# A change to a kernel

A Trainium2 kernel in Tile. Each change is traced through the code before it is run; then its result is given, and at the end why.

## The inputs

From the reference program:

~~~python
D_MODEL = 1024
BATCH = 1
SEQ = 4096
DEPTH = 1
D_MIX = D_MODEL
HEAD_DIM = 64
N_HEADS = 8
N_KV_HEADS = 2
Q_PER_KV = N_HEADS // N_KV_HEADS
D_ATTN = N_HEADS * HEAD_DIM
D_KV = N_KV_HEADS * HEAD_DIM
WINDOW = 128
BLOCK = 128
N_GM_GROUPS = 8
GM_GROUP_DIM = 64
D_GM = N_GM_GROUPS * GM_GROUP_DIM
CHUNK = 128
D_IN = D_ATTN + 2 * D_KV + D_ATTN + 3 * D_GM
EPS = 1e-6
NEG_INF = -1e30
kernel_name = "hymba_style_bidir_attn_gmlp_hybrid"
_first_inputs = setup_inputs
_narrow_inputs = setup_inputs
_drawn_inputs = setup_inputs
def setup_inputs(seed: int = 0) -> dict:
    key = jax.random.key(seed)
    ks = jax.random.split(key, 12)
    f32 = jnp.float32
    x = jax.random.normal(ks[0], (BATCH, SEQ, D_MODEL), f32)
    c = jax.random.normal(ks[1], (BATCH, D_MODEL), f32)
    w_ada = jax.random.normal(ks[2], (DEPTH, D_MODEL, 3 * D_MODEL), f32) * D_MODEL ** -0.5
    b_ada = jax.random.normal(ks[3], (DEPTH, 3 * D_MODEL), f32) * 0.02
    norm_gain = 1.0 + 0.01 * jax.random.normal(ks[4], (DEPTH, D_MODEL), f32)
    w_in = jax.random.normal(ks[5], (DEPTH, D_MODEL, D_IN), f32) * D_MODEL ** -0.5
    q_gain = 1.0 + 0.01 * jax.random.normal(ks[6], (DEPTH, HEAD_DIM), f32)
    k_gain = 1.0 + 0.01 * jax.random.normal(ks[7], (DEPTH, HEAD_DIM), f32)
    sink = jax.random.normal(ks[8], (DEPTH, N_HEADS), f32) * 0.5
    w_s = jax.random.normal(ks[9], (DEPTH, N_GM_GROUPS, CHUNK, CHUNK), f32) * (0.5 * CHUNK ** -0.5)
    b_s = 1.0 + 0.01 * jax.random.normal(ks[10], (DEPTH, N_GM_GROUPS, CHUNK), f32)
    w_out = jax.random.normal(ks[11], (DEPTH, D_MIX, D_MODEL), f32) * D_MIX ** -0.5
    return {"x": x, "c": c, "w_ada": w_ada, "b_ada": b_ada, "norm_gain": norm_gain,
            "w_in": w_in, "q_gain": q_gain, "k_gain": k_gain, "sink": sink,
            "w_s": w_s, "b_s": b_s, "w_out": w_out}
def setup_inputs(seed=0):
    import zlib
    import numpy as np
    out = dict(_first_inputs(seed))
    spreads = {}
    factors = {'norm_gain': 8.0, 'q_gain': 8.0, 'k_gain': 8.0, 'sink': 8.0, 'b_s': 8.0}
    for name, (base, spread) in spreads.items():
        noise = np.random.default_rng([zlib.crc32(name.encode()), seed]).standard_normal(out[name].shape)
        drawn = base * np.exp(spread * noise) if base else spread * noise
        out[name] = __import__('jax').numpy.asarray(drawn.astype(out[name].dtype))
    for name, factor in factors.items():
        out[name] = (out[name] * factor).astype(out[name].dtype)
    return out
def setup_inputs(seed=0):
    out = dict(_narrow_inputs(seed))
    wider = {'norm_gain': 3.51, 'q_gain': 6.61, 'k_gain': 7.17, 'b_s': 6.65}
    for name, times in wider.items():
        mean = out[name].mean()
        out[name] = (mean + times * (out[name] - mean)).astype(out[name].dtype)
    return out
def setup_inputs(seed=0):
    import zlib
    import numpy as np
    out = dict(_drawn_inputs(seed))
    spreads = {}
    factors = {}
    for name, (base, spread) in spreads.items():
        noise = np.random.default_rng([zlib.crc32(name.encode()), seed]).standard_normal(out[name].shape)
        drawn = base * np.exp(spread * noise) if base else spread * noise
        out[name] = __import__('jax').numpy.asarray(drawn.astype(out[name].dtype))
    for name, factor in factors.items():
        out[name] = (out[name] * factor).astype(out[name].dtype)
    return out
~~~

## The kernel

This version passes the check below. Parts that the changes do not touch are left out, as marked.

~~~python
import math
from contextlib import ExitStack
import concourse.bass as bass
import concourse.tile as tile
from concourse import mybir
from concourse.masks import make_identity
F32 = mybir.dt.float32
F32R = mybir.dt.float32r
AF = mybir.ActivationFunctionType
ALU = mybir.AluOpType
AX = mybir.AxisListType
PSUM = bass.MemoryType.PSUM
DRAM = bass.MemoryType.DRAM
P = 128
S = 4096
D = 1024
KC = D // P
NB = S // P
NH = 8
NKV = 2
QPK = NH // NKV
HD = 64
NG = 8
DA = NH * HD
DKV = NKV * HD
DG = NG * HD
C1 = 2 * DA + 2 * DKV
C2 = 3 * DG
EPS = 1e-6
MASKED = -1e34
TUNE = dict(pin0=4, pin1=4, pinx=1, pinb=1, sqb=2, gfb=3, pk=3, pq=0, pg=0, bg0=4, vm=[[], ["v0", "v1", "g0", "g1",
# ... lines 32 to 35 left out
def body(tc, x, xT, c, cT, w_adaT, b_adaT, w_gate, b_gate, ngT, w_in, q_gain, k_gain, sink, wsT, bsT, w_out, out):
    nc = tc.nc
    V, A, G, T = nc.vector, nc.scalar, nc.gpsimd, nc.tensor
    ctx = ExitStack()
    const = ctx.enter_context(tc.tile_pool(name="const", bufs=1))
    dram = ctx.enter_context(tc.tile_pool(name="dram", bufs=1, space=DRAM))
    yT = [[dram.tile([P, 4, P], F32, name=f"yT{b}_{h}") for h in range(2)] for b in range(NB)]
    chained = [False]
    def pe(ins):
        if chained[0]:
            tc.keep_in_program_order(ins)
    def mm(ps, lhsT, rhs, start, stop):
        pe(T.matmul(ps, lhsT, rhs, start=start, stop=stop))
    def tr(ps, src):
        pe(T.transpose(ps, src, ident))
    def flat(t):
        return t.rearrange("p a b -> p (a b)")
    ident = const.tile([P, P], F32, name="ident")
    ones = const.tile([P, P], F32, name="ones")
    mhalf = const.tile([P, 16], F32, name="mhalf")
    rstd = const.tile([P, NB], F32, name="rstd")
    gcol = const.tile([P, KC], F32, name="gcol")
    shift = const.tile([P, KC], F32, name="shift")
    scol = const.tile([P, KC], F32, name="scol")
    scolg = const.tile([P, KC], F32, name="scolg")
    bada = const.tile([P, 2, KC], F32, name="bada")
    ng = const.tile([P, KC], F32, name="ng")
    bias2 = const.tile([P, C2], F32, name="bias2")
    def rsqrt_mean(dst, src, n, width):
        V.tensor_scalar(dst, src, 1.0 / n, EPS, ALU.mult, ALU.add)
        G.tensor_tensor(dst, dst, mhalf[:, :width], ALU.pow)
    def proj_ops(ps, n, xh, xl, wh, wl, c0, first=True, last=True):
        def one(k, j):
            l, r = ((xh, wh), (xh, wl), (xl, wh))[j]
            mm(ps[:, :n], l[k] if isinstance(l, list) else l[:, k], r[k][:, c0 : c0 + n], first and k == 0 and j == 0, last and k == KC - 1 and j == 2)
        return [[(lambda k=k, j=j: one(k, j)) for j in range(3)] for k in range(KC)]
    def split_x(pool, xr, b, eng, bufs=2, pin=False):
        xh = pool.tile([P, KC, P], F32R, tag="xh", name=f"xh{b}", bufs=bufs)
        xl = pool.tile([P, KC, P], F32R, tag="xl", name=f"xl{b}", bufs=bufs)
        A.copy(xh, xr)
        ins = eng.tensor_tensor(xl, xr, xh.bitcast(F32), ALU.subtract)
        if pin:
            tc.keep_in_program_order(ins)
        return xh, xl
    def load_xT(pool, b, bufs=2, tail=False):
        t = pool.tile([P, KC, P], F32, tag="xraw", name=f"xraw{b}" + "v" * tail, bufs=bufs)
        nc.sync.dma_start(t, xT[b])
        return t
    ps_mm, ps_s, ps_t, ps_o = (
        ctx.enter_context(tc.tile_pool(name=f"ps_{t}", bufs=2, space=PSUM)) for t in ("mm", "s", "t", "o")
    )
    turn = [0]
    def bank(kinds, name):
        t = kinds[turn[0] % len(kinds)]
        turn[0] += 1
        pool = {"m": ps_mm, "s": ps_s, "t": ps_t, "o": ps_o}[t]
        return pool.tile([P, 512], F32, tag="mm" if t == "m" else t, name=name)
    p1 = ExitStack()
    base = ctx.enter_context(tc.tile_pool(name="base", bufs=1))
    right = ExitStack()
    wr = right.enter_context(tc.tile_pool(name="w1", bufs=1, side="right"))
    CA = DA + 2 * DKV
    w1h, w1l, wgh, wgl = [], [], [], []
    for k in range(KC):
        w1h.append(wr.tile([P, CA], F32R, name=f"w1h{k}"))
        w1l.append(wr.tile([P, CA], F32R, name=f"w1l{k}"))
    for k in range(KC):
        wgh.append(base.tile([P, DA], F32R, tag=f"h{k}", name=f"wgh{k}"))
        wgl.append(base.tile([P, DA], F32R, tag=f"l{k}", name=f"wgl{k}"))
    bias1 = base.tile([P, C1], F32, tag="bias1", name="bias1")
    ap = base
    cp = p1.enter_context(tc.tile_pool(name="c1", bufs=1))
    negd = cp.tile([P, 3, 3, P], F32, name="negd")
    pow2 = cp.tile([P, NH + NKV], F32, name="pow2")
    kgain = cp.tile([P, HD], F32, name="kgain")
    nsink = cp.tile([P, NH], F32, name="nsink")
    sinkb = cp.tile([P, NH], F32, name="sinkb")
    kT = [[cp.tile([P, 3, P], F32R, name=f"kT{j}_{i}") for i in range(2)] for j in range(NKV)]
# ... lines 114 to 116 left out
    NS = 3
    LAG = 3
    def load1(b):
        d = blk.setdefault(b, {})
        d["xr"] = load_xT(ap, b)
        load_tok(b)
    def load_tok(b, pool=None):
        d = blk[b]
        xt = (pool or ap).tile([P, D], F32, tag="xtok", name=f"xtok{b}", bufs=1)
        ins = nc.sync.dma_start(xt, x[b * P : (b + 1) * P])
        if b >= NS and TUNE["pinx"]:
            tc.keep_in_program_order(ins)
        d["xt"] = xt
    def stats1(b):
        xt = blk[b]["xt"]
        A.activation(xt, xt, AF.Square, accum_out=rstd[:, b : b + 1])
        rsqrt_mean(rstd[:, b : b + 1], rstd[:, b : b + 1], D, 1)
    def split1(b):
        blk[b]["xh"], blk[b]["xl"] = split_x(ap, blk[b]["xr"], b, G, pin=TUNE["pin0"] <= b <= TUNE["pin1"])
    def post(b, n, ps):
        {"k": post_kv, "q": post_q, "g": post_g}[n](b, ps)
    def main1(b, n, ps, done):
        w, wh, wl, c0, cost = {
            "k": (2 * DKV, w1h, w1l, DA, 109),
            "q": (DA, w1h, w1l, 0, 216),
            "g": (DA, wgh, wgl, 0, 216),
        }[n]
        fs = [f for kk in proj_ops(ps, w, blk[b]["xh"], blk[b]["xl"], wh, wl, c0) for f in kk]
        if done:
            last = fs[-1]
            fs[-1] = lambda: (last(), done(b, n, ps))
        return [(cost, f) for f in fs]
    def mains1(i):
        parts = []
        if NS <= i < NB:
            parts = [(i, n) for n in TUNE["order"]]
        if i == NB - 1:
            parts.remove((i, "g"))
        if i == NB:
            parts = [(NB - 1, "g")]
        if i >= NB:
            parts += [(f, "f") for f in TUNE["vm"][i - NB]]
        ops = []
        for b, n in parts:
            if n == "f":
                ops += main_f(b)
            else:
                ps = ps_mm.tile([P, 512], F32, tag="mm", name=f"p{n}{b}")
                ops += main1(b, n, ps, post)
        return ops
    NC = 4
    xs, w2, vfs, gfs = {}, {}, {}, {}
    raws2, n_split, sqs = {}, {"x": 0, "v": 0, "g": 0}, []
    fill = [f for part in TUNE["vm"] for f in part]
    last_use = {int(f[1]): n for n, f in enumerate(fill)}
    def load_v(b):
        if b < NC:
            raws2[b] = load_xT(base, b, tail=True)
    def split_v(b):
        while n_split["x"] < NC and (n_split["x"] < 2 or last_use[n_split["x"] - 2] < b):
            n = n_split["x"]
            xs[n] = split_x(base, raws2[n], f"{n}v", G)
            n_split["x"] += 1
            load_v(n + 2)
    def split_wf(n, upto):
        while n_split[n] < min(upto, KC // 2):
            n_split[n] += 1
            split_w2(n, n_split[n] - 1)
    def evac_v(b, ps):
        vfs[b] = vr.tile([P, NG, HD], F32, tag="vf", name=f"vf{b}", bufs=NC)
        V.scalar_tensor_tensor(flat(vfs[b]), ps, rstd[:, b : b + 1], bias2[:, DG : 2 * DG], ALU.mult, ALU.add)
    def evac_g(b, ps):
        if b < 2:
            gfs[b] = base.tile([P, DG], F32, tag="bgw", name=f"gfm{b}", bufs=2)
        else:
            if b == 2:
                t = base.tile([P, D], F32, tag="xtok", name="gfm23", bufs=1)
                gfs[2], gfs[3] = t[:, :DG], t[:, DG:]
        V.scalar_tensor_tensor(gfs[b], ps, rstd[:, b : b + 1], bias2[:, 2 * DG :], ALU.mult, ALU.add)
    def norm_v(b, sq):
        vf = vfs[b]
        A.activation(sq, vf, AF.Square)
        ss = base.tile([P, NG], F32, tag="ssv", name=f"ssv{b}", bufs=4)
        V.tensor_reduce(ss, sq, axis=AX.X, op=ALU.add)
        rsqrt_mean(ss, ss, HD, NG)
        V.tensor_mul(vf, vf, ss.unsqueeze(2).to_broadcast([P, NG, HD]))
    def fill_norm(b):
        if not sqs:
            sqs.append(base.tile([P, C1], F32, tag="bias1", name="sqs"))
        norm_v(b, sqs[0][:, (b % 2) * DG : (b % 2 + 1) * DG].rearrange("p (g d) -> p g d", g=NG))
    def main_f(f):
        n, b = f[0], int(f[1])
        ps = ps_mm.tile([P, 512], F32, tag="mm", name=f"p{n}2_{b}")
        box = {}
        def start():
            split_v(fill.index(f))
            split_wf(n, KC)
            box["f"] = [q for kk in proj_ops(ps, DG, *xs[b], *w2[n], 0) for q in kk]
        def end():
            if n == "v":
                evac_v(b, ps)
                if TUNE["vn"]:
                    fill_norm(b)
            else:
                evac_g(b, ps)
            split_v(fill.index(f) + 1)
        ops = [(0, start)] + [(216, lambda n=n: box["f"][n]()) for n in range(3 * KC)]
        return ops + [(0, end)]
    with tc.tile_pool(name="start", bufs=1) as st:
        scb = st.tile([P, D], F32, name="scb")
        qgain = st.tile([P, HD], F32, name="qgain")
# ... lines 228 to 232 left out
        G.memset(pow2[:, NH:], 1.0)
        nc.sync.dma_start(scb, c.to_broadcast([P, D]))
        A.activation(scb, scb, AF.Silu)
        nc.sync.dma_start(scolg, cT)
        A.activation(scolg, scolg, AF.Silu)
        nc.sync.dma_start(bada, b_adaT)
        nc.sync.dma_start(ng, ngT)
        V.tensor_scalar_add(bada[:, 1], bada[:, 1], 1.0)
        def ada_col(part, k, dst):
            w = st.tile([P, D], F32, tag="wada", name=f"wada{part}_{k}", bufs=4)
            r0 = part * D + k * P
            nc.sync.dma_start(w, w_adaT[r0 : r0 + P])
            V.tensor_tensor_reduce(w, w, scb, 1.0, 0.0, ALU.mult, ALU.add, dst[:, k : k + 1])
        pss = {}
        for p, t, names in ((ps_mm, "mm", ("pkk",)), (ps_s, "s", ("q0", "q1")), (ps_t, "t", ("g0", "g1")), (ps_o, "o", ("pk2", "q2"))):
            for n in names:
                pss[n] = p.tile([P, 512], F32, tag=t, name=f"start_{n}")
# ... lines 250 to 254 left out
        def start_x(b):
# ... lines 256 to 258 left out
            else:
                xh, xl = [], []
                for i in range(2):
                    t = [base.tile([P, KC // 2, P], (F32, F32R, F32R)[j], tag=("ph", "ph", "pl")[j], name=f"x2{i}{j}", bufs=4)
# ... lines 263 to 270 left out
                proj_ops(pss[b, n], w, blk[b]["xh"], blk[b]["xl"], wh, wl, c0, n != "k" or b != 1, n != "k" or b != 0)
# ... lines 272 to 274 left out
        def masks():
            tmp = st.tile([P, D], F32, tag="xtok", name="tmp", bufs=1)
# ... lines 277 to 290 left out
        def bias_step(k):
            ada_col(0, k, shift)
            sk, (raw, rawg) = shift[:, k : k + 1], raws[k]
            V.tensor_add(sk, sk, bada[:, 0, k : k + 1])
            if k == 0:
                V.tensor_scalar_mul(bias1[:, :CA], raw, sk)
                A.activation(bias1[:, CA:], rawg, AF.Copy, scale=sk)
            else:
                V.scalar_tensor_tensor(bias1[:, :CA], raw, sk, bias1[:, :CA], ALU.mult, ALU.add)
                t = base.tile([P, 2, DA], F32, tag="qT", name=f"tb{k}", bufs=2)[:, 0]
                A.activation(t, rawg, AF.Copy, scale=sk)
                G.tensor_tensor(bias1[:, CA:], bias1[:, CA:], t, ALU.add)
        xr0 = None
        def scale_step(k):
# ... lines 305 to 308 left out
            raw = st.tile([P, CA], F32, tag="raw", name=f"w1raw{k}", bufs=4)
            tag, bufs = ("th", 1) if k % 4 == 3 else ("gf", 3)
            rawg = base.tile([P, DA], F32, tag=tag, name=f"wgraw{k}", bufs=bufs)
# ... lines 312 to 321 left out
        for k in range(KC):
# ... lines 323 to 326 left out
            t = base.tile([P, DA], F32, tag="qf", name=f"tg{k}", bufs=2)
# ... lines 328 to 358 left out
    hq = p1.enter_context(tc.tile_pool(name="q1", bufs=1, reuse_waits="tile"))
    hp = p1.enter_context(tc.tile_pool(name="h1", bufs=2, reuse_waits="tile"))
    def alloc_qk(b):
        d = blk[b]
        if "ss" not in d:
            d["ss"] = hp.tile([P, NH + NKV], F32, tag="ss", name=f"ss{b}")
            d["sq"] = hq.tile([P, NH + NKV, HD], F32, tag="sq", name=f"sq{b}", bufs=TUNE["sqb"])
    def post_kv(b, pk):
# ... lines 367 to 369 left out
        kvf = hq.tile([P, 2, NKV, HD], F32, tag="kvf", name=f"kvf{b}", bufs=2)
# ... lines 371 to 376 left out
        vs = hp.tile([P, NKV, 2, HD], F32R, tag="vs", name=f"vs{b}", bufs=5)
# ... lines 378 to 385 left out
    def post_q(b, pq):
        d = blk[b]
        rs = rstd[:, b : b + 1]
        qf = base.tile([P, NH, HD], F32, tag="qf", name=f"qf{b}", bufs=2)
        V.scalar_tensor_tensor(flat(qf), pq, rs, bias1[:, :DA], ALU.mult, ALU.add)
        d["q"] = qf
        alloc_qk(b)
        A.activation(d["sq"][:, :NH], qf, AF.Square)
        d["done"] = d.get("done", 0) + 1
        if d["done"] == 2:
            norm_qk(b)
    def rnorm(b, c0, c1):
        sq, ss = blk[b]["sq"][:, c0:c1], blk[b]["ss"][:, c0:c1]
        V.tensor_reduce(ss, sq, axis=AX.X, op=ALU.add)
        rsqrt_mean(ss, ss, HD, c1 - c0)
        if c0 == 0:
            V.tensor_mul(ss, ss, pow2[:, c0:c1])
    def norm_qk(b):
        d = blk[b]
        if b >= TUNE["ksplit"]:
            rnorm(b, 0, NH + NKV)
            norm_k(b)
        else:
            rnorm(b, 0, NH)
        norm_q(b)
    def norm_k(b):
        d = blk[b]
        ss, k = d["ss"], d["k"]
        E = G if b < TUNE["pk"] else V
        E.tensor_mul(k, k, ss[:, NH:].unsqueeze(2).to_broadcast([P, NKV, HD]))
        E.tensor_mul(k, k, kgain.unsqueeze(1).to_broadcast([P, NKV, HD]))
    def norm_q(b):
        d = blk[b]
        ss, qf = d["ss"], d["q"]
        E1 = V if TUNE["qeng"] == "V" and b >= TUNE["pq"] else G
        E1.tensor_mul(qf, qf, ss[:, :NH].unsqueeze(2).to_broadcast([P, NH, HD]))
    def post_g(b, pg):
        gf = base.tile([P, DA], F32, tag="gf", name=f"gf{b}", bufs=TUNE["gfb"])
        V.scalar_tensor_tensor(gf, pg, rstd[:, b : b + 1], bias1[:, DA + 2 * DKV :], ALU.mult, ALU.add)
        blk[b]["gf"] = gf
    def tr_k(b):
        pt = ps_t.tile([P, P], F32, tag="t", name=f"pkT{b}")
        tr(pt, flat(blk[b]["k"]))
        for j in range(NKV):
            src = pt[j * HD : (j + 1) * HD]
            hi, lo = (t[:, b % 3] for t in kT[j])
            A.copy(hi[:HD], src)
            A.copy(hi[HD:], src)
            V.tensor_tensor(lo[:HD], src, hi[:HD].bitcast(F32), ALU.subtract)
    def tr_q(b):
        d = blk[b]
        d["qT"] = base.tile([P, NH, P], F32R, tag="qT", name=f"qT{b}", bufs=2)
        qf = flat(d["q"])
        pt = ps_s.tile([P, 4, P], F32, tag="s", name=f"pqT{b}")
        for i in range(4):
            tr(pt[:, i], qf[:, i * P : (i + 1) * P])
        for e in range(2):
            src = pt[e * HD : (e + 1) * HD]
            hi, lo = d["qT"][:HD, e::2], d["qT"][HD:, e::2]
            A.copy(hi, src)
            V.tensor_tensor(lo, src, hi.bitcast(F32), ALU.subtract)
    def slots(b):
        by = {(b + r) % 3: b + r for r in (-1, 0, 1) if 0 <= b + r < NB}
        s = sorted(by)
        assert s[-1] - s[0] + 1 == len(s)
        return by, s[0], s[-1] + 1
    def silu1(bs):
        for b in bs:
            g = blk[b]["gf"]
            t = base.tile([P, DA], F32, tag="th", name=f"th{b}", bufs=1)
            A.activation(t, g, AF.Tanh, scale=0.5)
            if b < TUNE["pg"]:
                G.tensor_scalar(t, t, 1.0, 1.0, ALU.add, ALU.mult)
                G.tensor_tensor(g, g, t, ALU.mult)
            else:
                V.scalar_tensor_tensor(g, t, 1.0, g, ALU.add, ALU.mult)
    def qk(b, h):
        d = blk[b]
        j, i = divmod(h, QPK)
        _, s0, s1 = slots(b)
        if i == 0:
            d["m", j] = hp.tile([P, QPK], F32, tag="mx", name=f"mx{b}_{j}")
            d["pr", j] = []
            d["den", j] = hp.tile([P, QPK], F32, tag="den", name=f"den{b}_{j}")
        m = d["m", j]
        pss = ps_s.tile([P, 3, P], F32, tag="s", name=f"s{b}_{h}")
        for a in range(2):
            mm(pss[:, s0:s1], d["qT"][:, h], kT[j][a][:, s0:s1], a == 0, a == 1)
        t = hp.tile([P, 3, P], F32, tag="pr", name=f"pr{b}_{h}", bufs=8)
# ... lines 475 to 478 left out
        A.activation(t, t, AF.Exp, bias=m[:, i : i + 1], scale=-1.0, accum_out=d["den", j][:, i : i + 1])
        if i == QPK - 1:
            softmax(b, j)
    def softmax(b, j):
        d = blk[b]
        _, s0, s1 = slots(b)
        m = d["m", j]
        den = d["den", j]
        es = hp.tile([P, QPK], F32, tag="es", name=f"es{b}_{j}")
# ... lines 488 to 494 left out
    def pt_(b, j, a):
        d = blk[b]
        pt = ps_t.tile([P, QPK, P], F32, tag="t", name=f"pT{b}_{j}_{a}")
        for i in range(QPK):
            tr(pt[:, i], d["pr", j][i][:, a])
        ph = base.tile([P, QPK, P], F32R, tag="ph", name=f"ph{b}_{j}_{a}", bufs=4)
        pl = base.tile([P, QPK, P], F32R, tag="pl", name=f"pl{b}_{j}_{a}", bufs=4)
        A.copy(ph, pt)
        V.tensor_tensor(pl, pt, ph.bitcast(F32), ALU.subtract)
        d["p", j, a] = ph, pl
    def pv_(b, j, a):
        d = blk[b]
        by, s0, s1 = slots(b)
        if a == s0:
            d["po", j] = ps_o.tile([P, QPK, P], F32, tag="o", name=f"po{b}_{j}")
        po = d["po", j]
        lhs = flat(blk[by[a]]["vs"][:, j])
        ph, pl = d["p", j, a]
        mm(po, lhs, ph, a == s0, False)
        mm(po, lhs, pl, False, a == s1 - 1)
        if a == s1 - 1:
            if j == 0:
                d["y"] = hp.tile([P, 4, P], F32, tag="y", name=f"y{b}")
            lo = hp.tile([HD, QPK, P], F32, tag="lo", name=f"lo{b}_{j}", bufs=1)
# ... lines 519 to 521 left out
    def finish1(b):
        d = blk[b]
        V.tensor_tensor(d["y"], d["y"], d["pg"], ALU.mult)
        (nc.scalar if b == NB - 1 else nc.sync).dma_start(yT[b][0], d["y"])
    def tr_g(b):
        d = blk[b]
        pt = ps_s.tile([P, 4, P], F32, tag="s", name=f"gT{b}")
        for i in range(4):
            tr(pt[:, i], d["gf"][:, i * P : (i + 1) * P])
        d["pg"] = pt
    def bg_bias2(n):
# ... lines 533 to 536 left out
        w = ap.tile([P, 512], F32, tag="bgw", name=f"bgw{n}", bufs=2)
# ... lines 538 to 545 left out
    def end_bias2(t):
        acc = bias2[:, 512 * t : 512 * t + 512]
        pb = ps_t.tile([P, 512], F32, tag="t", name=f"pb2_{t}")
        mm(pb, ones, acc, True, True)
        A.copy(acc, pb)
    def sides1(i):
        s = []
        def add(pos, f):
            s.append((pos, len(s), f))
# ... lines 555 to 566 left out
        if 0 <= a < NB:
# ... lines 568 to 573 left out
            seq = [(j, q) for j in range(NKV) for q in range(s0, s1)]
            for n, (j, q) in enumerate(seq):
                add(TUNE["pt0"] + TUNE["ptd"] * n, lambda j=j, q=q: pt_(a, j, q))
                add(TUNE["pt0"] + TUNE["ptd"] * n + TUNE["pvlag"], lambda j=j, q=q: pv_(a, j, q))
            add(TUNE["trg"], lambda: tr_g(a))
            add(max(TUNE["fin"], TUNE["pt0"] + TUNE["ptd"] * 5 + TUNE["pvlag"] + 0.001), lambda: finish1(a))
        if i == NB - 1:
            add(0.3, load_w2)
            add(0.31, load_w2)
            add(0.4, lambda: load_v(0))
            add(0.41, lambda: load_v(1))
        if i == NB:
            add(TUNE["vx"], lambda: split_v(0))
            for m in range(KC // 2):
                add(TUNE["wv0"] + TUNE["wvd"] * m, lambda m=m: split_wf("v", m + 1))
        for m in range(KC // 2):
            pos = TUNE["wg0"] + TUNE["wgd"] * m
            if i == NB + int(pos):
                add(pos % 1, lambda m=m: split_wf("g", m + 1))
        if i <= NB:
            add(TUNE["trk"], lambda: tr_k(i - 1))
            add(TUNE["trq"], lambda: tr_q(i - 1))
        return sorted(s, key=lambda t: t[:2])
    def run_iter(i):
        side = sides1(i)
        ops = mains1(i)
        total = sum(cst for cst, _ in ops)
        t = 0
        for cst, f in ops:
            while side and side[0][0] * total <= t:
                side.pop(0)[2]()
            f()
            t += cst
        for _, _, f in side:
            f()
    def end_bias1(c0, w):
        pb = ps_mm.tile([P, 512], F32, tag="mm", name=f"pb1_{c0}")
        mm(pb[:, :w], ones, bias1[:, c0 : c0 + w], True, True)
        A.copy(bias1[:, c0 : c0 + w], pb[:, :w])
    post(0, "k", pss[0, "k"])
    post(1, "k", pss[1, "k"])
# ... lines 615 to 617 left out
    pss[2, "g"] = ps_mm.tile([P, 512], F32, tag="mm", name="pg2")
    for kk in proj_ops(pss[2, "g"], DA, blk[2]["xh"], blk[2]["xl"], wgh, wgl, 0):
        for f in kk:
            f()
    for n, b in TUNE["sb"]:
# ... lines 623 to 627 left out
    for b in range(2):
        tr_k(b)
        tr_q(b)
    vr = None
    c2 = {"u": 0, "v": DG, "g": 2 * DG}
    def halves(name):
        out = []
        for i, t in enumerate(("qf", "qf", "gf", "th", "qT", "qT", "gf", "ph", "pl", "ph", "pl", "ph", "pl", "ph")):
            n = {"qf": 2, "gf": 3, "th": 1, "qT": 2, "ph": 4, "pl": 4}[t]
            if t == "qT":
                q = base.tile([P, 2, 512], F32R, tag=t, name=f"{name}{i}", bufs=n)
                out += [q[:, 0], q[:, 1]]
            else:
                out.append(base.tile([P, 512], F32R, tag=t, name=f"{name}{i}", bufs=n))
        return out
    def alloc_w2(pool, n):
        if n == "u":
            ts = halves("w2u")
            w2[n] = ts[::2], ts[1::2]
        else:
            w2[n] = [[pool.tile([P, DG], F32R, tag=f"{t}{k}", name=f"w2{n}{t}{k}") for k in range(KC)] for t in "hl"]
    pending = [(n, k2) for n in "vgu" for k2 in range(KC // 2)]
    loaded = {}
    def load_w2():
        if not pending:
            return
        n, k2 = pending.pop(0)
        c0 = C1 + c2[n]
        name = f"w2raw{n}{k2}"
        if (n, k2) == ("v", 1):
            raw = []
            for j in range(2):
                raw.append(base.tile([P, DG], F32, tag="bgw", name=f"{name}_{j}", bufs=2))
                nc.sync.dma_start(raw[j], w_in[(2 * k2 + j) * P : (2 * k2 + j + 1) * P, c0 : c0 + DG])
        else:
            if (n, k2) == ("v", 0):
                t = base.tile([P, D], F32, tag="xtok", name=name, bufs=1).rearrange("p (k c) -> p k c", k=2)
            else:
                t = vr.tile([P, 2, DG], F32, tag="raw2", name=name, bufs=3)
            raw = [t[:, j] for j in range(2)]
            src = w_in[2 * k2 * P : (2 * k2 + 2) * P, c0 : c0 + DG]
            nc.sync.dma_start(t, src.rearrange("(k p) c -> p k c", p=P))
        loaded[n, k2] = raw
    def split_w2(n, k2):
        raw = loaded.pop((n, k2))
        for j in range(2):
            k = 2 * k2 + j
            gk = gcol[:, k : k + 1]
            h, l = w2[n][0][k], w2[n][1][k]
            r = raw[j]
            if j == 0:
                V.tensor_scalar_mul(h, r, gk)
                V.scalar_tensor_tensor(l, r, gk, h.bitcast(F32), ALU.mult, ALU.subtract)
            else:
                G.tensor_scalar(r, r, gk, 1.0, ALU.mult, ALU.mult)
                A.copy(h, r)
                G.tensor_tensor(l, r, h.bitcast(F32), ALU.subtract)
        load_w2()
    for i in range(NS, NB + LAG):
        chained[0] = TUNE["ch0"] < i < NB + TUNE["unch"]
        run_iter(i)
        if i == NB - 1:
            right.close()
            vr = right.enter_context(tc.tile_pool(name="w2v", bufs=1, side="right", reuse_waits="tile"))
            alloc_w2(vr, "v")
            alloc_w2(base, "g")
            for _ in range(3):
                load_w2()
    chained[0] = False
    p1.close()
    p2 = ExitStack()
    alloc_w2(base, "u")
    hp = p2.enter_context(tc.tile_pool(name="h2", bufs=2, reuse_waits="tile"))
    ybuf = [base.tile([P, 512], F32, tag="gf", name="ybuf0", bufs=3), base.tile([P, 512], F32, tag="pl", name="ybuf1", bufs=4)]
    ybuf.append(hp.tile([P, 512], F32, name="ybuf2", bufs=1))
    gate = None
    nx = [0]
    def split2(b):
        nx[0] += 1
        xs[b] = split_x(base, load_xT(base, b), b, V if nx[0] < 3 else G)
    def proj2(b, n):
        ps = bank("mo" if b >= NC else "m", f"p{n}2_{b}")
        for kk in proj_ops(ps, DG, *xs[b], *w2[n], 0):
            for f in kk:
                f()
        return ps
    def hl_v(b, vh, vl):
        c = b % NC
        vf = vfs.pop(b)
        A.copy(vh[:, :, c], vf)
        V.tensor_tensor(vl[:, :, c], vf, vh[:, :, c].bitcast(F32), ALU.subtract)
    def gmlp_v(b, vh, vl):
        evac_v(b, proj2(b, "v"))
        sq = base.tile([P, D], F32, tag="xtok", name=f"sqv{b}", bufs=1)
        norm_v(b, sq[:, :DG].rearrange("p (g d) -> p g d", g=NG))
        hl_v(b, vh, vl)
    def gmlp_u(b, ug):
        c = b % NC
        pu = proj2(b, "u")
        V.scalar_tensor_tensor(ug[:, c], pu, rstd[:, b : b + 1], bias2[:, :DG], ALU.mult, ALU.add)
        V.tensor_mul(ug[:, c], ug[:, c], gfs.pop(b))
    def gmlp_gu(b, ug):
        pg = proj2(b, "g")
        gf = base.tile([P, DG], F32, tag="bgw", name=f"gfm{b}", bufs=2)
        V.scalar_tensor_tensor(gf, pg, rstd[:, b : b + 1], bias2[:, 2 * DG :], ALU.mult, ALU.add)
        A.activation(gf, gf, AF.Silu)
        gfs[b] = gf
        gmlp_u(b, ug)
    def gmlp_mix(b0, vh, vl, ug):
        for g2 in range(NG // 2):
            ps = ps_s.tile([P, 2, NC * HD], F32, tag="s", name=f"sv{b0}_{g2}")
            for gi in range(2):
                g = 2 * g2 + gi
                for i, (l, r) in enumerate(((wsh, vh), (wsh, vl), (wsl, vh))):
                    mm(ps[:, gi], l[:, g], flat(r[:, g]), i == 0, i == 2)
            for gi in range(2):
                g = 2 * g2 + gi
                dst = ug[:, :, g * HD : (g + 1) * HD]
                V.scalar_tensor_tensor(dst, ps[:, gi].rearrange("p (c e) -> p c e", c=NC), bs[:, g : g + 1], dst,
                                       ALU.add, ALU.mult)
        for c in range(NC):
            pt = ps_t.tile([P, 4, P], F32, tag="t", name=f"yT{b0}_{c}")
            for i in range(4):
                tr(pt[:, i], ug[:, c, i * P : (i + 1) * P])
            y = ybuf[(b0 + c) % 3]
            A.copy(y, flat(pt))
            nc.scalar.dma_start(yT[b0 + c][1], y.rearrange("p (a b) -> p a b", a=4))
    def bg_gate(k):
        nonlocal gate
        if k == 0:
            gate = base.tile([P, C1], F32, tag="bias1", name="gate")[:, :D]
        w = vr.tile([P, D], F32, tag="raw2", name=f"wg{k}", bufs=3)
        nc.sync.dma_start(w, w_gate[k * P : (k + 1) * P])
        if k == 0:
            V.tensor_scalar_mul(gate, w, scolg[:, 0:1])
        else:
            V.scalar_tensor_tensor(gate, w, scolg[:, k : k + 1], gate, ALU.mult, ALU.add)
    def end_gate():
        w = vr.tile([P, D], F32, tag="raw2", name="bgate", bufs=3)
        nc.sync.dma_start(w, b_gate.to_broadcast([P, D]))
        for i in range(2):
            cs = slice(i * 512, (i + 1) * 512)
            ps = ps_t.tile([P, 512], F32, tag="t", name=f"gps{i}")
            mm(ps, ones, gate[:, cs], True, True)
            V.tensor_tensor(gate[:, cs], ps, w[:, cs], ALU.add)
    woraw, woh2 = {}, []
    wo = [None] * KC
    def load_wo(k):
        woraw[k] = vr.tile([P, D], F32, tag="raw2", name=f"woraw{k}", bufs=3)
        nc.sync.dma_start(woraw[k], w_out[k * P : (k + 1) * P])
        (V if k < 6 else G).tensor_mul(woraw[k], woraw[k], gate)
    def split_wo(k):
        raw = woraw[k]
        if k < KC // 2:
            wo[k] = [[base.tile([P, 512], F32R, tag=f"{t}{2 * k + i}", name=f"wo{t}{k}_{i}") for i in range(2)] for t in "hl"]
        else:
            if not woh2:
                woh2.extend(halves("wo"))
            t = woh2[4 * k - 16 : 4 * k - 12]
            wo[k] = [t[:2], t[2:]]
        for i in range(2):
            r = raw[:, i * 512 : (i + 1) * 512]
            h, l = wo[k][0][i], wo[k][1][i]
            A.copy(h, r)
            V.tensor_tensor(l, r, h.bitcast(F32), ALU.subtract)
    wsh = hp.tile([P, NG, P], F32R, name="wsh", bufs=1)
    wsl = hp.tile([P, NG, P], F32R, name="wsl", bufs=1)
    bs = hp.tile([P, NG], F32, name="bs", bufs=1)
    for b0 in range(0, NB, NC):
        vh = hp.tile([P, NG, NC, HD], F32R, tag="vh", name=f"vh{b0}", bufs=1)
        vl = hp.tile([P, NG, NC, HD], F32R, tag="vl", name=f"vl{b0}", bufs=1)
        ug = hp.tile([P, NC, DG], F32, tag="ug", name=f"ug{b0}", bufs=2)
        if b0 == 0:
            for m in range(KC // 2):
                split_w2("u", m)
            for b in range(NC):
                A.activation(gfs[b], gfs[b], AF.Silu)
            for b in range(NC):
                if not TUNE["vn"]:
                    fill_norm(b)
                hl_v(b, vh, vl)
            wsr = vr.tile([P, D], F32, tag="raw2", name="wsr", bufs=3)
            wsr3 = wsr.rearrange("p (g t) -> p g t", g=NG)
            nc.sync.dma_start(wsr3, wsT)
            nc.sync.dma_start(bs, bsT)
            A.copy(wsh, wsr3)
            G.tensor_tensor(wsl, wsr3, wsh.bitcast(F32), ALU.subtract)
            steps = [("u", b) for b in (2, 3, 0, 1)]
        else:
            steps = [(n, b) for b in range(b0, b0 + NC) for n in "vg"]
        steps.append(("v", b0 + NC))
        for (n, b), (_, nb) in zip(steps[:-1], steps[1:]):
            if nb != b and nb < NB and (n, b) != ("u", 2):
                split2(nb)
            if n == "v":
                gmlp_v(b, vh, vl)
                continue
# ... lines 825 to 832 left out
            if NB - 2 <= b:
                load_wo(b - (NB - 2))
        gmlp_mix(b0, vh, vl, ug)
    p2.close()
    p3 = ExitStack()
    hp = p3.enter_context(tc.tile_pool(name="h3", bufs=1, reuse_waits="tile"))
    xp = p3.enter_context(tc.tile_pool(name="x3", bufs=4, reuse_waits="tile"))
    ld = {}
    def y_tile(b, dt, tag, name):
        pool, bufs = (base, 2) if b % 3 < 2 else (hp, 1)
        return pool.tile([P, KC, P], dt, tag=tag, name=f"{name}{b}", bufs=bufs)
    def load3(b):
        yr = y_tile(b, F32, "xraw", "yr")
        for h in range(2):
            nc.sync.dma_start(yr[:, 4 * h : 4 * h + 4], yT[b][h])
        xt = xp.tile([P, D], F32, tag="xt3", name=f"xt3_{b}")
        nc.sync.dma_start(xt, x[b * P : (b + 1) * P])
        ld[b] = yr, xt
    def split3(b):
        yr, _ = ld[b]
        yh, yl = y_tile(b, F32R, "xh", "yh"), y_tile(b, F32R, "xl", "yl")
        A.copy(yh, yr)
        V.tensor_tensor(yl, yr, yh.bitcast(F32), ALU.subtract)
        return yh, yl
    woh = [[None] * KC for _ in range(2)]
    wol = [[None] * KC for _ in range(2)]
    def out_block(b, group, i):
        _, xt = ld[b]
        V.tensor_tensor(xt[:, i * 512 : (i + 1) * 512], group, xt[:, i * 512 : (i + 1) * 512], ALU.add)
        nc.sync.dma_start(out[b * P : (b + 1) * P, i * 512 : (i + 1) * 512], xt[:, i * 512 : (i + 1) * 512])
    NF = 1
    first = []
    for b in range(NF):
        load3(b)
    for k in range(KC):
        split_wo(k)
        if k + 2 < KC:
            load_wo(k + 2)
        for i in range(2):
            woh[i][k], wol[i][k] = wo[k][0][i], wo[k][1][i]
        if k == 0:
            for b in range(NF):
                yh, yl = split3(b)
                for i in range(2):
                    ps = bank("most", f"po3_{b}_{i}")
                    first.append((b, i, ps, proj_ops(ps, 512, yh, yl, woh[i], wol[i], 0)))
        for _, _, _, g in first:
            for f in g[k]:
                f()
    for b, i, ps, _ in first:
        out_block(b, ps, i)
    for b in range(NF, NB):
        load3(b)
        yh, yl = split3(b)
        for i in range(2):
            ps = bank("most", f"po3_{b}_{i}")
            for kk in proj_ops(ps, 512, yh, yl, woh[i], wol[i], 0):
                for f in kk:
                    f()
            out_block(b, ps, i)
    p3.close()
    right.close()
    ctx.close()
def kernel(x, c, w_ada, b_ada, norm_gain, w_in, q_gain, k_gain, sink, w_s, b_s, w_out):
# ... lines 897 to 899 left out
    def cols(a, n):
        return np.ascontiguousarray(np.asarray(a).reshape(n, KC, P).transpose(2, 0, 1))
    x = np.asarray(x).reshape(S, D)
    w_ada = np.asarray(w_ada).reshape(D, 3 * D)
    b_ada = np.asarray(b_ada).reshape(3, D)
    arrays = {
        "x": np.ascontiguousarray(x),
        "xT": np.ascontiguousarray(x.reshape(NB, P, KC, P).transpose(0, 3, 2, 1)),
        "c": np.ascontiguousarray(np.asarray(c).reshape(1, D)),
        "cT": cols(c, 1).reshape(P, KC),
# ... lines 910 to 913 left out
        "ngT": cols(norm_gain, 1).reshape(P, KC),
        "w_in": np.ascontiguousarray(np.asarray(w_in).reshape(D, C1 + C2)),
        "q_gain": np.ascontiguousarray(np.asarray(q_gain).reshape(1, HD)),
        "k_gain": np.ascontiguousarray(np.asarray(k_gain).reshape(1, HD)),
        "sink": np.ascontiguousarray(np.asarray(sink).reshape(1, NH)),
        "wsT": np.ascontiguousarray(np.asarray(w_s).reshape(NG, P, P).transpose(2, 0, 1)),
        "bsT": np.ascontiguousarray(np.asarray(b_s).reshape(NG, P).T),
        "w_out": np.ascontiguousarray(np.asarray(w_out).reshape(D, D)),
    }
    nc = bacc.Bacc("TRN2", target_bir_lowering=False, num_devices=1)
    args = [
        nc.dram_tensor(n, a.shape, mybir.dt.from_np(a.dtype), kind="ExternalInput").ap() for n, a in arrays.items()
    ]
    args.append(nc.dram_tensor("out", (S, D), F32, kind="ExternalOutput").ap())
    with tile.TileContext(nc) as tc:
        body(tc, *args)
    r = run_bass_kernel_spmd(nc, [arrays], core_ids=[0])
    return r.results[0]["out"].reshape(1, S, D)
~~~

## The check

Each version is built for the chip and then run in the instruction-level simulator with its race detector on. The run must end, and the outputs must be finite and agree with the reference within bounds. A version can fail by a data race, a semaphore race, a deadlock, NaN or inf, wrong values, a read of memory that it has not written, or a refusal by the build. The simulator fills memory that was never written with NaN and refuses most reads of bytes that still belong to an earlier tile. Tile gives a tile its slot at its first write; tiles of one tag take their slots in the order in which the code first writes them, while other ready work may be reordered; a deadlock over slots is found when the kernel is built. The race detector takes semaphore waits and drains, with what follows from them, as order. Queue order serves between TensorE's matmuls and transposes, except in the row-tile case below; on another engine it does not order a compute instruction's write after an earlier compute instruction's read, whatever the distance. It also counts as data races, when nothing orders them, two engines on one PSUM bank and 32-partition quadrant, reads included; two matmuls from different row tiles of one tiling mode into one bank and quadrant; and two Pool instructions in which different Q7 cores both read or both write the same 16 partitions, the cores being counted from each operand's start partition. A wait on an engine's compute instruction covers its earlier compute instructions. Most reads of SBUF or PSUM bytes last written under another tensor's name are refused, padding included.

## Change 1, to the kernel above

~~~diff
--- before.py
+++ after.py
@@ -40,6 +40,7 @@
     const = ctx.enter_context(tc.tile_pool(name="const", bufs=1))
     dram = ctx.enter_context(tc.tile_pool(name="dram", bufs=1, space=DRAM))
     yT = [[dram.tile([P, 4, P], F32, name=f"yT{b}_{h}") for h in range(2)] for b in range(NB)]
+    wB = {m: dram.tile([P, KC // 2, 512], F32, name=f"wB_{m}") for m in ("B11", "T2", "T3", "T1", "B21", "B22", "T4")}
     chained = [False]
     def pe(ins):
         if chained[0]:
@@ -770,26 +771,146 @@
             ps = ps_t.tile([P, 512], F32, tag="t", name=f"gps{i}")
             mm(ps, ones, gate[:, cs], True, True)
             V.tensor_tensor(gate[:, cs], ps, w[:, cs], ALU.add)
-    woraw, woh2 = {}, []
-    wo = [None] * KC
-    def load_wo(k):
-        woraw[k] = vr.tile([P, D], F32, tag="raw2", name=f"woraw{k}", bufs=3)
-        nc.sync.dma_start(woraw[k], w_out[k * P : (k + 1) * P])
-        (V if k < 6 else G).tensor_mul(woraw[k], woraw[k], gate)
-    def split_wo(k):
-        raw = woraw[k]
-        if k < KC // 2:
-            wo[k] = [[base.tile([P, 512], F32R, tag=f"{t}{2 * k + i}", name=f"wo{t}{k}_{i}") for i in range(2)] for t in "hl"]
-        else:
-            if not woh2:
-                woh2.extend(halves("wo"))
-            t = woh2[4 * k - 16 : 4 * k - 12]
-            wo[k] = [t[:2], t[2:]]
+    chunk = {}
+    def wo_rows(k):
+        chunk["r"] = []
+        for kk in (k, k + KC // 2):
+            t = vr.tile([P, D], F32, tag="raw2", name=f"woraw{kk}", bufs=3)
+            nc.sync.dma_start(t, w_out[kk * P : (kk + 1) * P])
+            V.tensor_mul(t, t, gate)
+            chunk["r"].append(t)
+    def wo_sums(k):
+        ra, rb = chunk["r"]
+        t = vr.tile([P, D], F32, tag="raw2", name=f"wosum{k}", bufs=3)
+        b11, b12, b21, b22 = ra[:, :512], ra[:, 512:], rb[:, :512], rb[:, 512:]
+        t1, t2 = t[:, :512], t[:, 512:]
+        V.tensor_tensor(t1, b12, b11, ALU.subtract)
+        V.tensor_tensor(t2, b22, t1, ALU.subtract)
+        V.tensor_tensor(b12, b22, b12, ALU.subtract)
+        for m, src in (("B11", b11), ("T1", t1), ("T2", t2), ("T3", b12), ("B21", b21), ("B22", b22)):
+            nc.sync.dma_start(wB[m][:, k], src)
+        chunk["t4"] = (b21, t2)
+    def wo_last(k):
+        b21, t2 = chunk["t4"]
+        V.tensor_tensor(b21, b21, t2, ALU.subtract)
+        nc.sync.dma_start(wB["T4"][:, k], b21)
+    SUMS = ("S1", "S2", "S3", "S4")
+    ORDER = (("A11", "B11", "X"), ("S2", "T2", "Y"), ("S3", "T3", "Z"), ("S1", "T1", "Y"), ("A12", "B21", "X"),
+             ("S4", "B22", "Y"), ("A22", "T4", "Z"))
+    NP = NB // 2
+    wts, staged, raw3, opnd, sums3, xt3, banks, part = {}, {}, {}, {}, {}, {}, {}, {}
+    def stage_w(m, i, pool, tag, bufs):
+        t = pool.tile([P, 2, 512], F32, tag=tag, name=f"st{m}_{i}", bufs=bufs)
+        nc.sync.dma_start(t, wB[m][:, 2 * i : 2 * i + 2])
+        staged[m, i] = t
+    def split_wm(m, i, eng=None):
+        t = staged.pop((m, i))
+        for j in range(2):
+            h, l = (wts[m][a][2 * i + j] for a in range(2))
+            A.copy(h, t[:, j])
+            (eng or V).tensor_tensor(l, t[:, j], h.bitcast(F32), ALU.subtract)
+    def load3(p):
         for i in range(2):
-            r = raw[:, i * 512 : (i + 1) * 512]
-            h, l = wo[k][0][i], wo[k][1][i]
-            A.copy(h, r)
-            V.tensor_tensor(l, r, h.bitcast(F32), ALU.subtract)
+            for h in range(2):
+                nc.sync.dma_start(raw3[p % 2][i][:, 4 * h : 4 * h + 4], yT[2 * p + i][h])
+    def load_x3(p):
+        for i in range(2):
+            b = 2 * p + i
+            nc.sync.dma_start(xt3[p % 2][i], x[b * P : (b + 1) * P])
+    def quarters(p):
+        r = raw3[p % 2]
+        return {f"A{i + 1}{h + 1}": flat(r[i][:, 4 * h : 4 * h + 4]) for i in range(2) for h in range(2)}
+    def sum3(p, names):
+        q = quarters(p) | sums3
+        for n in names:
+            a, b, op = {"S1": ("A21", "A22", ALU.add), "S2": ("S1", "A11", ALU.subtract),
+                        "S3": ("A11", "A21", ALU.subtract), "S4": ("A12", "S2", ALU.subtract)}[n]
+            G.tensor_tensor(sums3[n], q[a], q[b], op)
+    def prep3(p, i):
+        n = ORDER[i][0]
+        src = (quarters(p) | sums3)[n]
+        h, l = opnd[n]
+        A.copy(flat(h), src)
+        V.tensor_tensor(flat(l), src, flat(h).bitcast(F32), ALU.subtract)
+    def prod3(p, i):
+        n, m, z = ORDER[i]
+        if i == 0:
+            banks.update(
+                (z, pool.tile([P, 512], F32, tag=t, name=f"o{z}{p}")) for z, pool, t in (("X", ps_mm, "mm"), ("Y", ps_o, "o"), ("Z", ps_s, "s"))
+            )
+        ps, (xh, xl), (wh, wl) = banks[z], opnd[n], wts[m]
+        for k in range(KC // 2):
+            for j, (l, r) in enumerate(((xh, wh), (xh, wl), (xl, wh))):
+                pe(T.matmul(ps, l[:, k], r[k], start=i < 3 and k == 0 and j == 0, stop=k == KC // 2 - 1 and j == 2,
+                            skip_group_check=i >= 3))
+    def post3(p, i):
+        p1, u2, u4 = part["p1"], part["u2"], ybuf[0]
+        if i == 0:
+            A.copy(p1, banks["X"])
+        if i == 1:
+            V.tensor_tensor(u2, banks["Y"], p1, ALU.add)
+        if i == 3:
+            V.tensor_tensor(u4, banks["Y"], p1, ALU.add)
+    def out3(p, i):
+        (x11, x12), (x21, x22) = ((t[:, :512], t[:, 512:]) for t in xt3[p % 2])
+        z = None
+        if i == 0:
+            G.tensor_tensor(x12, x12, part["p1"], ALU.add)
+        if i == 1:
+            G.tensor_tensor(x21, x21, part["u2"], ALU.add)
+        if i == 3:
+            G.tensor_tensor(x22, x22, ybuf[0], ALU.add)
+            z, dst, b, h = "Z", x22, 1, 1
+        if i == 4:
+            z, dst, b, h = "X", x11, 0, 0
+        if i == 5:
+            z, dst, b, h = "Y", x12, 0, 1
+        if i == 6:
+            z, dst, b, h = "Z", x21, 1, 0
+        if z:
+            V.tensor_tensor(dst, banks[z], dst, ALU.add)
+            r0 = (2 * p + b) * P
+            nc.sync.dma_start(out[r0 : r0 + P, h * 512 : (h + 1) * 512], dst)
+    def w_tiles(ts):
+        return ts[:4], ts[4:]
+    def before_last():
+        t = {n: [vr.tile([P, 512], F32R, tag=f"{n}{k}", name=f"wo3{n}{k}") for k in range(KC)] for n in "hl"}
+        wts["B11"], wts["T2"] = (t["h"][:4], t["l"][:4]), (t["h"][4:], t["l"][4:])
+        raw3[0] = [base.tile([P, KC, P], F32, tag="xraw", name=f"yr{i}", bufs=2) for i in range(2)]
+        load3(0)
+        for m, i in (("B11", 0), ("B11", 1), ("T2", 0)):
+            stage_w(m, i, vr, "raw2", 3)
+        g = base.tile([P, C1], F32, tag="bias1", name="s12")
+        sums3["S1"], sums3["S2"] = g[:, :512], g[:, 512:1024]
+        o = base.tile([P, 2, 4, P], F32R, tag="xtok", name="oA11", bufs=1)
+        opnd["A11"] = o[:, 0], o[:, 1]
+        opnd["S2"] = [vr.tile([P, 4, P], F32R, tag="vf", name=f"oS2{a}", bufs=NC) for a in "hl"]
+        part["p1"], part["u2"] = (vr.tile([P, 512], F32, tag="vf", name=n, bufs=NC) for n in ("p1", "u2"))
+    def before_last2():
+        split_wm("B11", 0)
+        split_wm("B11", 1)
+        sum3(0, ("S1", "S2"))
+        prep3(0, 0)
+        stage_w("T2", 1, vr, "raw2", 3)
+        split_wm("T2", 0)
+        split_wm("T2", 1)
+        prep3(0, 1)
+    def behind_last():
+        sums3.update((n, base.tile([P, 512], F32, tag="bgw", name=n, bufs=2)) for n in ("S3", "S4"))
+        sum3(0, ("S3", "S4"))
+        for i, m in enumerate(("T3", "T1")):
+            wts[m] = [[base.tile([P, 512], F32R, tag=f"{t}{4 * i + k}", name=f"wo{m}{t}{k}") for k in range(4)] for t in "hl"]
+        xx = [base.tile([P, 2, 4, P], F32R, tag=t, name=f"o{t}{i}", bufs=2) for t in ("xh", "xl") for i in range(2)]
+        for n, o in zip(("S3", "S1", "A12", "S4"), xx):
+            opnd[n] = o[:, 0], o[:, 1]
+        for i in range(2):
+            stage_w("T3", i, vr, "raw2", 3)
+            split_wm("T3", i)
+        prep3(0, 2)
+        prod3(0, 0)
+        post3(0, 0)
+        prod3(0, 1)
+        post3(0, 1)
     wsh = hp.tile([P, NG, P], F32R, name="wsh", bufs=1)
     wsl = hp.tile([P, NG, P], F32R, name="wsl", bufs=1)
     bs = hp.tile([P, NG], F32, name="bs", bufs=1)
@@ -815,12 +936,16 @@
             steps = [("u", b) for b in (2, 3, 0, 1)]
         else:
             steps = [(n, b) for b in range(b0, b0 + NC) for n in "vg"]
+            if b0 + NC == NB:
+                steps[5], steps[6] = steps[6], steps[5]
         steps.append(("v", b0 + NC))
         for (n, b), (_, nb) in zip(steps[:-1], steps[1:]):
-            if nb != b and nb < NB and (n, b) != ("u", 2):
+            if nb != b and nb < NB and (n, b) != ("u", 2) and nb not in xs:
                 split2(nb)
             if n == "v":
                 gmlp_v(b, vh, vl)
+                if b == NB - 1:
+                    before_last()
                 continue
             if n == "u":
                 gmlp_u(b, ug)
@@ -830,66 +955,67 @@
                 bg_gate(b - 8)
             if b == 17:
                 end_gate()
-            if NB - 2 <= b:
-                load_wo(b - (NB - 2))
+            if 18 <= b < 30:
+                (wo_rows, wo_sums, wo_last)[b % 3]((b - 18) // 3)
+            if b == NB - 2:
+                before_last2()
+        if b0 + NC == NB:
+            behind_last()
         gmlp_mix(b0, vh, vl, ug)
     p2.close()
     p3 = ExitStack()
     hp = p3.enter_context(tc.tile_pool(name="h3", bufs=1, reuse_waits="tile"))
-    xp = p3.enter_context(tc.tile_pool(name="x3", bufs=4, reuse_waits="tile"))
-    ld = {}
-    def y_tile(b, dt, tag, name):
-        pool, bufs = (base, 2) if b % 3 < 2 else (hp, 1)
-        return pool.tile([P, KC, P], dt, tag=tag, name=f"{name}{b}", bufs=bufs)
-    def load3(b):
-        yr = y_tile(b, F32, "xraw", "yr")
-        for h in range(2):
-            nc.sync.dma_start(yr[:, 4 * h : 4 * h + 4], yT[b][h])
-        xt = xp.tile([P, D], F32, tag="xt3", name=f"xt3_{b}")
-        nc.sync.dma_start(xt, x[b * P : (b + 1) * P])
-        ld[b] = yr, xt
-    def split3(b):
-        yr, _ = ld[b]
-        yh, yl = y_tile(b, F32R, "xh", "yh"), y_tile(b, F32R, "xl", "yl")
-        A.copy(yh, yr)
-        V.tensor_tensor(yl, yr, yh.bitcast(F32), ALU.subtract)
-        return yh, yl
-    woh = [[None] * KC for _ in range(2)]
-    wol = [[None] * KC for _ in range(2)]
-    def out_block(b, group, i):
-        _, xt = ld[b]
-        V.tensor_tensor(xt[:, i * 512 : (i + 1) * 512], group, xt[:, i * 512 : (i + 1) * 512], ALU.add)
-        nc.sync.dma_start(out[b * P : (b + 1) * P, i * 512 : (i + 1) * 512], xt[:, i * 512 : (i + 1) * 512])
-    NF = 1
-    first = []
-    for b in range(NF):
-        load3(b)
-    for k in range(KC):
-        split_wo(k)
-        if k + 2 < KC:
-            load_wo(k + 2)
+    raw3[1] = [hp.tile([P, KC, P], F32, name=f"yr3_{i}") for i in range(2)]
+    for q in range(2):
+        xt3[q] = [hp.tile([P, D], F32, name=f"xt3_{q}{i}") for i in range(2)]
+    o = hp.tile([P, 2, 4, P], F32R, name="oA22")
+    opnd["A22"] = o[:, 0], o[:, 1]
+    hv = halves("wo")
+    wts["B21"], wts["B22"] = w_tiles(hv[:8]), w_tiles(hv[8:])
+    late = ("T1", "B21", "B22", "T4")
+    stages = [(m, i) for m in late for i in range(2)]
+    for m, i in stages[:3]:
+        stage_w(m, i, hp, "stage", 3)
+    load_x3(0)
+    load3(1)
+    pend = stages[3:]
+    def ready(m):
         for i in range(2):
-            woh[i][k], wol[i][k] = wo[k][0][i], wo[k][1][i]
-        if k == 0:
-            for b in range(NF):
-                yh, yl = split3(b)
-                for i in range(2):
-                    ps = bank("most", f"po3_{b}_{i}")
-                    first.append((b, i, ps, proj_ops(ps, 512, yh, yl, woh[i], wol[i], 0)))
-        for _, _, _, g in first:
-            for f in g[k]:
-                f()
-    for b, i, ps, _ in first:
-        out_block(b, ps, i)
-    for b in range(NF, NB):
-        load3(b)
-        yh, yl = split3(b)
-        for i in range(2):
-            ps = bank("most", f"po3_{b}_{i}")
-            for kk in proj_ops(ps, 512, yh, yl, woh[i], wol[i], 0):
-                for f in kk:
-                    f()
-            out_block(b, ps, i)
+            split_wm(m, i, (V, G)[i])
+            if pend:
+                stage_w(*pend.pop(0), hp, "stage", 3)
+    r2 = [vr.tile([P, 2, 512], F32R, tag="raw2", name=f"woT4_{i}", bufs=3) for i in range(3)]
+    wts["T4"] = w_tiles([t[:, j] for t in r2 for j in range(2)]
+                        + [base.tile([P, 512], F32R, tag="pl", name="woT4_6", bufs=4), hp.tile([P, 512], F32R, name="woT4_7")])
+    prep3(0, 3)
+    ready("T1")
+    prep3(0, 4)
+    out3(0, 0)
+    out3(0, 1)
+    for p in range(NP):
+        if p:
+            if p + 1 < NP:
+                load_x3(p + 1)
+                sum3(p + 1, SUMS)
+        for i in range(7):
+            if p or i > 1:
+                prod3(p, i)
+                post3(p, i)
+                out3(p, i)
+            if i == 3 and p + 2 < NP:
+                load3(p + 2)
+            if p == 0:
+                if 1 <= i < 4:
+                    ready(late[i])
+                if 1 <= i < 3:
+                    prep3(0, i + 4)
+                if i == 2:
+                    load_x3(1)
+                    sum3(1, SUMS)
+                for q in {3: (0, 1, 2), 4: (3, 4), 5: (5,), 6: (6,)}.get(i, ()):
+                    prep3(1, q)
+            elif p + 1 < NP:
+                prep3(p + 1, i)
     p3.close()
     right.close()
     ctx.close()
~~~

### Trace

1. The hunks in order.
 - Hunk 1 adds seven DRAM tiles `wB_*`, each `[P, 4, 512]` F32.
 - Hunk 2 replaces `load_wo`/`split_wo` with `wo_rows`, `wo_sums`, `wo_last` (tag `raw2`, 3 slots). It adds the seven-product tables (`ORDER`, `SUMS`), the pair helpers (`load3`, `sum3`, `prep3`, `prod3`, `post3`, `out3`) and three set-up functions. These use tags `xraw`, `xh`, `xl`, `vf`, `bias1`, `xtok`, `bgw`, `h*`, `l*` and PSUM tags `mm`, `o`, `s`.
 - Hunk 3 swaps `steps[5]` and `steps[6]` in the last group, adds `nb not in xs` to the `split2` condition, and calls `before_last()`.
 - Hunk 4 runs the weight chunks over `18 <= b < 30`, then `before_last2()` and `behind_last()`, and rewrites the last phase by pairs of blocks.

2. Are the weight sums right? With `t1 = b12 - b11` and `t2 = b22 - t1`, the next line overwrites `b12` by `b22 - b12`, after `t1` has read it. `b21 - t2` is the negative of the usual T4. The schedule is b=18 rows, 19 sums, 20 last, ..., 27, 28, 29 for k=3. Each chunk allocates three `raw2` tiles, matching the 3 slots. All four chunks are written to `wB` in full: `[:, k]`, k=0..3. This holds.

3. Do the products give the output?
 - X holds A11·B11, then adds A12·B21, which is C11.
 - Y holds S2·T2, adds S1·T1, then S4·B22. With p1 added into `x12`, that is C12.
 - Z holds S3·T3. At i=3 `x22` has u4 = Y + p1, so Z + x22 is C22. Then A22·(−T4) is added, and with u2 in `x21` this is C21.

 The halves match too: `A12` is block 2p with K half 1, against `B21`, rows 512 to 1023. The algebra closes.

4. Do the accumulation flags work? `start=i < 3 and k == 0 and j == 0` opens X, Y and Z once each, in three different PSUM tiles. Products 3 to 6 carry no start, so they add where the bits were set. The Trainium skill's PSUM page says a matmul without `first_mm` accumulates where `has_written` is set, and that a synchronised read in the middle of a group is allowed. The reads in `post3` are of such partial sums, each behind its product's last matmul, which has `stop=True`. This closes.

5. What does the swap do in the last group? `steps` for b0=28 is v28, g28, v29, g29, v30, g30, v31, g31. Exchanging indices 5 and 6 gives v30, v31, g30, g31. At (v,30) the next nb is 31, absent from `xs`, so `split2(31)` runs. At (v,31) nb is 30, already present, so no reload. Blocks 30 and 31 fill the two `xh` slots, and both stay live until g30 and g31. The new test serves this group.

6. What does the same test do in other groups? For b0 ≥ 4 each nb is a new number, so `nb not in xs` is true and nothing changes. For b0 = 0 the steps are u2, u3, u0, u1, v4. Before the change:
 - (u,2) to (u,3) was excluded explicitly;
 - (u,3) to (u,0) called `split2(0)`;
 - (u,0) to (u,1) called `split2(1)`;
 - (u,1) to (v,4) called `split2(4)`.

 The question is whether 0 and 1 are already keys of `xs`.

7. `split_v` writes `xs[n] = split_x(base, raws2[n], f"{n}v", G)` for n from 0 up to `NC` = 4. The group-0 code calls `hl_v(b, ...)` for b=0..3, which pops `vfs[b]`. Those entries come only from the fill parts of `main_f`, whose `start` reads `xs[b]`. So all four keys exist. No printed line deletes from `xs`; `proj2` only reads `*xs[b]`. The hunk headers place the left-out loop lines 825 and 826 and 830 to 832 in the diff context. Lines 827 to 829 remain unseen, and they must hold the `gu` branch and the condition of `bg_gate`. Hence `0 in xs` and `1 in xs`, and both `split2(0)` and `split2(1)` are skipped.

8. Which tile does `gmlp_u(0)` now read? It reads `xs[0]`, the tiles `xh0v`/`xl0v`, from tags `xh`/`xl` with `bufs=2`. Two slots serve four tiles: `xh2v` and `xh3v` must each take the slot of an earlier tile. `split_v` respects this through `last_use[n_split["x"] - 2] < b`, which counts only fill uses. The removed `split2(0)` was what gave the u projection a fresh copy.

9. Is it a stale read or a wait? Tile's release of `xh0v` depends on every access to it, now including the matmuls of `pu2_0`. The first write of `xh2v` needs that release or that of `xh1v`, which waits in the same way for the matmuls of `pu2_1`. `pv2_2` reads `xh2v`. Both `pv2_2` and `pu2_0` are `ps_mm` tiles of tag `mm`, and tiles of one tag are first written in code order, with `pv2_2` well ahead. So `pu2_0` waits for `pv2_2`, that for `xh2v`, that for the release of `xh0v` or `xh1v`, and that for `pu2_0` or `pu2_1`, which comes behind `pu2_0`. No reordering of ready work opens the cycle, because the `mm` order is fixed. `xh3v` comes behind `xh2v` and waits in the same cycle.

10. Remaining places, briefly. `sum3` on GpSimd takes only SBUF operands, and PSUM reads are on A and V, so the engines are legal. `raw3[0]` at `before_last` takes the `xraw` slots after `split2(31)` has read them. `S3` and `S4` take the `bgw` slots after g31. In the pair loop `raw3` and `xt3` are reused as fixed tiles, ordered by Tile's dependencies on accesses. `load3(p + 2)` at i == 3 reloads `raw3[p % 2]`, whose quarters were prepared during pair p − 1. Nothing here is met before group 0.

11. Weighing: the algebra, flags and chunk schedule hold. The added `nb not in xs`, aimed at the last group, also drops the reloads of blocks 0 and 1 in the first group. That leaves a use of two tiles after their slots are needed by their successors, on every schedule. The forecast is a cycle over slots, found when the kernel is built. A refused stale read is the less likely form.

Verdict before the run: it deadlocks (chance of passing: 4 in 100).

### Result

The version deadlocked.

~~~text
DeadlockException: Deadlock detected!
Tile xh2v_9497 (needed by I-9499, InstTensorCopy from kernel.py::76) is waiting for a slot of tag 'xh' of pool 'base' (bufs=2); all of that tag's slots are held by xh0v_9098, xh1v_9104.
Tile xraw4_10002 (needed by I-10003, InstDMACopy from kernel.py::83) is waiting for a slot of tag 'xraw' of pool 'base' (bufs=2); all of that tag's slots are held by xraw2v_9102, xraw3v_9108.
Tile gate_10654 (needed by I-10657, InstTensorScalarPtr from kernel.py::763) is waiting for a slot of tag 'bias1' of pool 'base' (bufs=1); all of that tag's slots are held by sqs_9883.
Tile wg3_10955 (needed by I-10956, InstDMACopy from kernel.py::761) is waiting for a slot of tag 'raw2' of pool 'w2v' (bufs=3); all of that tag's slots are held by wg0_10655, wg1_10755, wg2_10855.
If the tiles on a line above must be live at the same time, raise bufs= for their tag or give some of them another tag.
  line 1054, in kernel: with tile.TileContext(nc) as tc:
~~~

## Trying a fix

Steps 7 to 9 found this: `xh2v_9497` waits for an `xh` slot (bufs=2) held by `xh0v_9098` and `xh1v_9104`, because `nb not in xs` suppresses `split2(0)` and `split2(1)`. The skip must apply only in the swapped last group; the later message lines follow from it.

~~~diff
--- before.py
+++ after.py
@@ -941,5 +941,5 @@
         steps.append(("v", b0 + NC))
         for (n, b), (_, nb) in zip(steps[:-1], steps[1:]):
-            if nb != b and nb < NB and (n, b) != ("u", 2) and nb not in xs:
+            if nb != b and nb < NB and (n, b) != ("u", 2) and (b0 + NC < NB or nb not in xs):
                 split2(nb)
             if n == "v":
~~~

Group 0 reloads blocks 0 and 1 again, so `xh0v` and `xh1v` can be released before `xh2v` and `xh3v`. In the group at 28 the test still skips second loads of 30 and 31. The risk lies in the last phase, hidden until now: slots of `raw2` and `pl`. By count `h3` needs 42 KiB per partition, about what `h2` held, and the operand reuse is ordered, so a pass is likelier. Chance of passing: 83 in 100.

The patched version passed the check.

The run confirms the one-line patch: the slot cycle is gone, and the rewritten last phase passes slots when the kernel is built and values and order in the simulator; the patched version was not run on a chip. The patch cures the fault for the check. It gives up only the skip in groups before the last, where the test had an effect in the first group alone: from 4 to 24 each `nb` is new, so those groups needed no exemption. It adds no order beyond the original reloads. The run does not measure the forecast's 42 KiB; it shows that the tiles fit.

## Why change 1 failed

The deciding rule is that a slot is freed only after every access to its tile, and tiles of one tag are first written in code order. The second part is given with the check; the first is Tile's rule that a tile's release depends on all its accesses, as step 9 has it.

Before the change, no test of `xs` stood in the condition, so the u projections of blocks 0 and 1 read reloaded tiles.

On a chip. The build stops while the instructions are being ordered, so no program exists and nothing reaches a chip.

The trace in hindsight. The forecast was right, and steps 7 to 9 hold.

Step 10 is false for p = 0: "whose quarters were prepared during pair p − 1". Pair 0 has no pair before it. Its quarters are prepared in `before_last2`, before the loop by `prep3(0, 4)`, and at i = 2 by `prep3(0, 6)`. All of these, like the sums in `sum3`, still precede `load3(2)` at i = 3.

Step 7 weighed lines 827 to 829, which are left out, but nothing in the cycle depends on them. The result settles step 11's doubt between a stale read and a slot cycle. The algebra, flags and `wB` schedule of steps 2 to 4 passed in the patched version, which keeps them.

To carry over. When a reload is made conditional on a dictionary key, list every earlier place that fills the key, and check whether the tile behind it must give its slot to a later tile of the same tag before the new last read.
